# A change to a kernel

A Trainium2 kernel in raw Bass. Each change is traced through the code before it is run; then its result is given, and at the end why.

## The inputs

From the reference program:

~~~python
D_MODEL = 1024
BATCH = 1
SEQ = 512
DEPTH = 2
CHUNK = 64
N_A_LAYERS = DEPTH // 2
N_B_LAYERS = DEPTH - N_A_LAYERS
A_HEADS = 8
A_HEAD_K = 128
A_HEAD_V = 128
A_QK_WIDTH = A_HEADS * A_HEAD_K
A_V_WIDTH = A_HEADS * A_HEAD_V
A_CONV = 4
A_CONV_WIDTH = 2 * A_QK_WIDTH + A_V_WIDTH
A_IN_WIDTH = 2 * A_QK_WIDTH + 2 * A_V_WIDTH + 2 * A_HEADS
B_HEADS = 16
B_HEAD_DIM = 64
B_WIDTH = B_HEADS * B_HEAD_DIM
LEFT_CHUNKS = 8
BAND = (LEFT_CHUNKS + 1) * CHUNK
REL_CLIP = 256
FFN_DIM = 2816
FFN_CONV = 3
EPS = 1e-6
NEG_INF = -1e30
DEPTH_2 = 1
N_HEADS_SB = 8
HEAD_DIM_SB = 64
D_SB = N_HEADS_SB * HEAD_DIM_SB
N_GROUPS_SGU = 8
GROUP_DIM_SGU = 64
D_SGU = N_GROUPS_SGU * GROUP_DIM_SGU
SGU_CHUNK = 128
Q_BLOCK = 128
IN_WIDTHS = (D_SB, D_SB, D_SB, D_SB, D_SGU, D_SGU, D_SGU, D_MODEL, D_MODEL)
D_IN = 4 * D_SB + 3 * D_SGU + 2 * D_MODEL
_drawn_inputs = setup_inputs
def setup_inputs(seed=0):
    out = dict(first_inputs(seed))
    for name, value in second_inputs(seed + 1).items():
        if name != "x":
            out[name + "_2"] = value
    return out
def setup_inputs(seed=0):
    import zlib
    import numpy as np
    out = dict(_drawn_inputs(seed))
    spreads = {}
    factors = {'a_out_norm': 4.032,
     'kv_norm': 8.0,
     'b_norm': 8.0,
     'b_rel_bias': 5.647,
     'f_norm': 2.693,
     'f_conv_b': 5.509,
     'sgu_ln_g_2': 3.434,
     'sgu_ln_b_2': 3.077,
     'b_spatial_2': 2.938}
    for name, (base, spread) in spreads.items():
        noise = np.random.default_rng([zlib.crc32(name.encode()), seed]).standard_normal(out[name].shape)
        drawn = base * np.exp(spread * noise) if base else spread * noise
        out[name] = __import__('jax').numpy.asarray(drawn.astype(out[name].dtype))
    for name, factor in factors.items():
        out[name] = (out[name] * factor).astype(out[name].dtype)
    return out
~~~

## The kernel

This version passes the check below. Parts that the changes do not touch are left out, as marked.

~~~python
from contextlib import ExitStack
import concourse.bass as bass
from concourse import mybir
F32 = mybir.dt.float32
F32R = mybir.dt.float32r
ALU = mybir.AluOpType
ACT = mybir.ActivationFunctionType
AX_X = mybir.AxisListType.X
P = 128
S = 512
D = 1024
KD = D // P
NC = S // P
HA = 8
F = 2816
KF = F // P
KH = KF // 2
PAIRS = 8
SBP = 4
GPP = 4
EPS = 1e-6
NEG = -1e30
EXT = S - 1 + P
TRI = 10 * P
SEG = [6 * P, 3 * P, P, 0]
LEVELS = [2, 4, 8, 16, 32, 64]
C_ID, C_ONE, C_CUM, C_SUF, C_M1, C_INCL2, C_NEGD, C_LEV = 0, 1, 2, 3, 4, 5, 7, 8
NCONST = C_LEV + len(LEVELS)
G_A, G_KV, G_B, G_F, G_FIN, G_2, G_FIN2 = 0, 8, 16, 24, 40, 48, 56
V_ACONV = 64
V_FCONV = V_ACONV + 96
V_FBIAS = V_FCONV + 264
V_AOUT = V_FBIAS + 88
NVEC = V_AOUT + 1
FROM_ONE_DVE = ("biased", "gy_ready", "mg_lo_ready", "mg_ready", "mixed_read", "ob_lo_ready", "sk_o_ready")
FROM_ONE_ACT = ("at_o_read", "mg_hi_ready", "o_ln", "probT_ready")
class Stage:
    def __init__(self, n, bodies, kc, slots, first, landed, src):
        self.n, self.bodies, self.kc, self.slots = n, bodies, kc, slots
        self.first, self.landed, self.src = first, landed, src
        self.follow = None
    def number(self, i, j):
        return i * self.n + (self.first + j)
# ... lines 44 to 59 left out
ORDER = ["delta", "a_out", "up0", "down0", "attn", "b_out", "up1", "down1", "stick_z", "stick", "sgu", "merge", "out"]
def build(nc, xT, w8, w11, w_gates, consts, vecs, a_log, dt_bias, rel_flip, ln_gb, w_spat, b_spat, outT,
# ... lines 62 to 65 left out
    with ctx:
        top = [16512]
        LIMIT = 229344
        def sb(name, shape, dt=F32, at=None):
            size = 4
            for d in shape[1:]:
                size *= d
            size = (size + 31) // 32 * 32
            where = top[0] if at is None else at
            assert where + size <= LIMIT, (name, where + size - LIMIT)
            if at is None:
                top[0] = where + size
            return nc.alloc_sbuf_tensor_at(name, list(shape), dt, offset=where)
        class Region:
            def __init__(self, start):
                self.at = start
            def sb(self, name, shape, dt=F32):
                size = 4
                for d in shape[1:]:
                    size *= d
                t = sb(name, shape, dt, at=self.at)
                self.at += (size + 31) // 32 * 32
                return t
        made = {}
        def ev(name):
            if name not in made:
                made[name] = ctx.enter_context(nc.semaphore(name))
            return made[name]
# ... lines 94 to 205 left out
        acc = ctx.enter_context(nc.psum_tensor("acc", [P, 3, S], F32))
        pa = ctx.enter_context(nc.psum_tensor("pa", [P, 2, S], F32))
        pb = ctx.enter_context(nc.psum_tensor("pb", [P, S], F32))
        pc = ctx.enter_context(nc.psum_tensor("pc", [P, S], F32))
        pd = ctx.enter_context(nc.psum_tensor("pd", [P, S], F32))
        ext_dram = nc.dram_tensor("ext_dram", [2 * PAIRS, EXT], F32, kind="Internal").ap()
        bias_dram = nc.dram_tensor("bias_dram", [2 * PAIRS, P, S], F32, kind="Internal").ap()
        row_dram = nc.dram_tensor("row_dram", [2, HA * NC, P], F32, kind="Internal").ap()
# ... lines 214 to 218 left out
        acc_done, acc_free = ev("acc_done"), ev("acc_free")
        def raw(s, j):
            return wraw[:, j * KH * P:(j * KH + s.kc) * P]
        def split(s, j, part):
            room = 2 * KH if s.slots == 2 else 2 * KD
            at = (j % s.slots) * room + part * s.kc
            return wsplit[:, at * P:(at + s.kc) * P]
        for name, after in zip(stages, stages[1:]):
            if st[name].slots == st[after].slots:
                st[name].follow = st[after]
        def normed(k):
            return tmp[:, k % 4, :] if k % 4 < 2 else tmp_more[:, k % 4 - 2, :]
        def chunks(ap):
            return ap.rearrange("p (t q) -> p t q", t=NC)
        def over_chunks(ap):
            return ap.unsqueeze(1).to_broadcast([P, NC, P])
        def each(eng, count, body):
            if count > 1:
                with eng.Fori(0, count - 1) as i:
                    body(i, False)
            body(count - 1, True)
        def each_ahead(eng, count, body):
            with eng.Fori(0, count - 2) as i:
                body(i, 2)
            body(count - 2, 1)
            body(count - 1, 0)
# ... lines 245 to 255 left out
            def load(s, i, j):
                dram = w8 if s.kc == KD else w11
                sp.dma_start(raw(s, j), dram[i * s.n + (s.src + j), :, :]).then_inc(raw_landed[j], 16)
# ... lines 259 to 302 left out
            def load_rows(i):
                pool.dma_start(crow[:], row_src[0, i, :].partition_broadcast(P)).then_inc(ev("crow_landed"), 16)
                pool.dma_start(brow[:], row_src[1, i, :].partition_broadcast(P)).then_inc(ev("brow_landed"), 16)
# ... lines 306 to 313 left out
                def load_bias(i):
                    pool.dma_start(bias[:], bias_dram.rearrange("(i e) p x -> i p e x", e=2)[i, :, :, :]
                                   ).then_inc(ev("bias_landed"), 16)
# ... lines 317 to 331 left out
                def weights_of(i):
                    nc.gpsimd.tensor_copy(wcur[:], wsp[:].rearrange("p (i e) t -> p i e t", e=2)[:, i, :, :]
                                          ).then_inc(ev("wcur_ready"), 1)
# ... lines 335 to 339 left out
        def _(pe):
            mm = nc.tensor.matmul
            turn = nc.tensor.transpose
            def product(s, j, out, a, b, k0, k1, x_at=0, first=0, last=None):
                last = s.kc - 1 if last is None else last
                whi = split(s, j, 0).rearrange("p (k n) -> p k n", k=s.kc)
                wlo = split(s, j, 1).rearrange("p (k n) -> p k n", k=s.kc)
                for k in range(k0, k1):
                    mm(out, whi[:, k, :], a[:, x_at + k, :], start=(k == first), stop=False)
                    mm(out, whi[:, k, :], b[:, x_at + k, :], start=False, stop=False)
                    m = mm(out, wlo[:, k, :], a[:, x_at + k, :], start=False, stop=(k == last))
                return m
            def tile(s, i, j, a=xhi, b=xlo, k0=0, k1=KD):
                if k0 == 0:
                    pe.wait_ge(w_lo_ready, s.number(i, j) + 1)
                    if s.first >= 32 or not isinstance(i, int) or s.number(i, j) >= s.slots:
                        pe.wait_ge(acc_free, s.number(i, j) + 1 - s.slots)
                m = product(s, j, acc[:, j % s.slots, :], a, b, k0, k1)
                if k1 == KD:
                    m.then_inc(acc_done, 1)
            def norm(n):
                pe.wait_ge(ev("ssq_added"), KD * (n + 1))
                mm(pd[:], ones, ssq[:], start=True, stop=True).then_inc(ev("norm_sum"), 1)
            def opening(s, m, i=0, js=(0, 1), a=xhi, b=xlo):
                lag = 3
                for k in range(KD + (lag if len(js) > 1 else 0)):
                    if k < KD:
                        pe.wait_ge(ev("x_lo_ready"), KD * m + k + 1)
                        tile(s, i, js[0], a, b, k0=k, k1=k + 1)
                    if len(js) > 1 and k >= lag:
                        tile(s, i, js[1], a, b, k0=k - lag, k1=k - lag + 1)
            pe.wait_ge(ev("consts_landed"), 32)
# ... lines 372 to 395 left out
            NL = len(LEVELS)
            def qk_norms(i):
                pe.wait_ge(ev("qk_squared"), i + 1)
                mm(pa[:, 0, :], ones, sq[:, 0, :], start=True, stop=True)
                mm(pa[:, 1, :], ones, sq[:, 1, :], start=True, stop=True).then_inc(ev("qk_sums"), 1)
            def out_pieces(o, hi, lo, ready, count, done, upto):
                if done == 0:
                    pe.wait_ge(acc_free, o.first)
                    pe.wait_ge(ready, count)
                for c in range(done, upto):
                    j, k = c // (KD - 1), c % (KD - 1)
                    tile(o, 0, j, hi, lo, k0=k, k1=k + 1)
            def delta(i, last):
# ... lines 409 to 430 left out
                for n in range(NL):
# ... lines 432 to 447 left out
                    m.then_inc(ev("join_done"), 1)
                    if not last and n in (0, 1, 2, 3):
                        tile(s, i, 2 + (n + 1) // 3, k0=[2, 5, 0, 3][n], k1=[3, 6, 1, 4][n])
                pe.wait_ge(ev("tt_ready"), (i + 1) * (NL + 1))
# ... lines 452 to 477 left out
            def residual(name, a, b):
                s = st[name]
                pe.wait_ge(acc_free, s.first)
                for j in range(s.n):
                    tile(s, 0, j, a, b, k0=KD - 1 if name in ("a_out", "b_out") and j < 2 else 0)
                with pe.Fori(1, s.bodies) as i:
                    for j in range(s.n):
                        tile(s, i, j, a, b)
# ... lines 486 to 506 left out
            def pieces(s, i, done, upto, last_x=(xhi, xlo)):
                while done < upto:
                    j, k0 = done // KD, done % KD
                    k1 = min(KD, k0 + upto - done)
                    tile(s, i, j, *(last_x if j == 2 else (xhi, xlo)), k0=k0, k1=k1)
                    done += k1 - k0
            def attention():
# ... lines 514 to 517 left out
                ahead = [0, 2, 4, 7, 9, 11, 14, 16, 19, 22, 24, 24]
                def body(i, more):
                    pe.wait_ge(acc_free, s.number(i, 1) + 1)
                    pe.wait_ge(ev("probT_ready"), i * 8 + 1)
                    for t in range(NC):
                        m = turn(pb[:, t * P:t * P + P], at_v[:, t * P:t * P + P], ident)
                    m.then_inc(ev("at_v_turned"), 1)
                    pe.wait_ge(acc_free, s.number(i, 2) + 1)
                    pe.wait_ge(ev("at_o_read"), i + 1)
                    for step in range(8 + 3):
                        if step < 8:
                            u, e, b = step, step // 4, step % 4
                            c = slice(64 * e, 64 * e + 64)
                            pe.wait_ge(ev("biased"), (i * 8 + u - 1 if u >= 2 else i * 8) + 1)
                            mm(pa[:, u % 2, 0:(b + 1) * P], at_q[c, b * P:b * P + P], at_k[c, 0:(b + 1) * P],
                               start=True, stop=True).then_inc(ev("scores_done"), 1)
                        if more:
                            pieces(s, i + 1, ahead[step], ahead[step + 1], (xq_hi, xq_lo))
                        else:
                            out_pieces(st["b_out"], ob_hi, ob_lo, ev("ob_lo_ready"), PAIRS, [0, 1, 2, 4, 5, 6, 8, 9, 11, 12, 13][step],
                                       [1, 2, 4, 5, 6, 8, 9, 11, 12, 13, 14][step])
                        if 2 <= step < 10:
                            u, b = step - 2, (step - 2) % 4
                            pe.wait_ge(ev("prob_ready"), i * 8 + (u + 1))
                            if u >= 2:
                                pe.wait_ge(ev("probT_ready"), i * 8 + (u - 1) + 1)
                            else:
                                pe.wait_ge(ev("at_vt_ready"), i + 1)
                            for k in range(b + 1):
                                m = turn([pb, pc][u % 2][:, k * P:k * P + P], prob[:, u % 4, k * P:k * P + P], ident)
                            m.then_inc(ev("prob_turned"), 1)
                        if step >= 3:
                            u, e, b = step - 3, (step - 3) // 4, (step - 3) % 4
                            pe.wait_ge(ev("probT_ready"), i * 8 + (u + 1) + 1)
                            for k in range(b + 1):
                                m = mm(pd[64 * e:64 * e + 64, b * P:b * P + P], at_vt[:, k, 64 * e:64 * e + 64],
                                       probT[:, u % 2, k * P:k * P + P], start=(k == 0), stop=(k == b))
                            m.then_inc(ev("pv_done"), 1)
                each_ahead(pe, PAIRS, body)
            def stick():
                s = st["stick"]
                pe.wait_ge(acc_free, s.first)
                pieces(s, 0, 0, 3 * KD)
                ahead = [0, 2, 5, 8, 11, 13, 15, 17, 19, 20, 20]
                def fill(i, more, done, upto):
                    if more:
                        pieces(s, i + 1, done, upto)
                    else:
                        pieces(st["sgu"], 0, done, upto)
                def outputs(i, e):
                    pe.wait_ge(ev("sw_ready"), i * 8 + (4 * e + 4))
                    for k in range(NC):
                        m = mm(pd[64 * e:64 * e + 64, k * P:S], sk_vt[:, k, 64 * e:64 * e + 64],
                               sw[:, e, SEG[k]:SEG[k] + (4 - k) * P], start=(k == 0), stop=(k == 3))
                    return m
                def body(i, more):
                    pe.wait_ge(acc_free, s.number(i, 2) + 1)
                    for t in range(NC):
                        m = turn(pb[:, t * P:t * P + P], sk_v[:, t * P:t * P + P], ident)
                    m.then_inc(ev("sk_v_turned"), 1)
                    pe.wait_ge(ev("sk_o_ready"), i + 1)
                    for step in range(8 + 2):
                        if step < 8:
                            u, e, k = step, step // 4, 3 - step % 4
                            c = slice(64 * e, 64 * e + 64)
                            if u >= 2:
                                pe.wait_ge(ev("zs_ready"), i * 8 + (u - 1))
                            mm(pa[:, u % 2, 0:(4 - k) * P], sk_k[c, k * P:k * P + P], sk_q[c, k * P:S],
                               start=True, stop=True).then_inc(ev("logits_done"), 1)
                        fill(i, more, ahead[step], ahead[step + 1])
                        if step >= 2:
                            u, e, k = step - 2, (step - 2) // 4, 3 - (step - 2) % 4
                            out = [pb, pc][u % 2]
                            pe.wait_ge(ev("sp_ready"), i * 8 + (u + 1))
                            if u >= 2:
                                pe.wait_ge(ev("drest"), i * 8 + (u - 1))
                            else:
                                pe.wait_ge(ev("sk_vt_ready"), i + 1)
                            for kk in range(k, NC):
                                lhs = cst[:, C_SUF, :] if kk == k else ones
                                m = mm(out[:, (kk - k) * P:(4 - k) * P], lhs, sp[:, e, SEG[kk]:SEG[kk] + (4 - kk) * P],
                                       start=(kk == k), stop=(kk == 3))
                            m.then_inc(ev("suffix_done"), 1)
                        if step == 8:
                            outputs(i, 0)
                    fill(i, more, 20, 24)
                    outputs(i, 1).then_inc(ev("sk_o_done"), 1)
                each_ahead(pe, SBP, body)
            def gating():
                s = st["sgu"]
                pe.wait_ge(acc_free, s.first)
                def body(i, last):
                    pe.wait_ge(acc_free, s.number(i, 0) + 1)
                    for t in range(NC):
                        m = turn(pb[:, t * P:t * P + P], gv[:, t * P:t * P + P], ident)
                    m.then_inc(ev("gv_turned"), 1)
                    if last:
                        tile(st["merge"], 0, 0)
                        tile(st["merge"], 0, 1)
                    else:
                        pieces(s, i + 1, 0, 2 * KD)
                    pe.wait_ge(ev("vn_spatial_ready"), i + 1)
                    pe.wait_ge(ev("wcur_ready"), i + 1)
                    pe.wait_ge(ev("mixed_read"), i + 1)
                    for e in range(2):
                        for t in range(NC):
                            m = mm(pc[64 * e:64 * e + 64, t * P:t * P + P], xc[:, 2 * t + e, :], wcur[:, e, :],
                                   start=True, stop=True)
                    m.then_inc(ev("mixed"), 1)
                    if not last:
                        pieces(s, i + 1, 2 * KD, 3 * KD)
                each(pe, GPP, body)
            def merge():
                s = st["merge"]
                pe.wait_ge(acc_free, s.first)
                def both_up(i):
                    pe.wait_ge(w_lo_ready, s.number(i, 2) + 1)
                    pe.wait_ge(acc_free, s.number(i, 2) - 2)
                    product(s, 2, acc[:, 2, :], ya_hi, ya_lo, 0, 4, last=3)
                    product(s, 2, pa[:, 0, :], yb_hi, yb_lo, 4, 8, x_at=-4, first=4).then_inc(acc_done, 1)
# ... lines 638 to 682 left out
        def _(act):
            A = nc.scalar.activation
            tables = nc.scalar.preload_act_table_set
            def cast(s, i, j):
                act.wait_ge(raw_landed[j], i * 16 + 16 * (s.landed[j] + 1))
                A(split(s, j, 0), raw(s, j), ACT.Copy).then_inc(w_hi_ready, 1)
            def cast_ahead(s, i, j, last):
                act.wait_ge(acc_done, s.number(i, j) + 1)
                if j + s.slots < s.n:
                    cast(s, i, j + s.slots)
                elif not last:
                    cast(s, i + 1, j + s.slots - s.n)
                elif s.follow:
                    cast(s.follow, 0, j + s.slots - s.n)
            def open_stage(name, js=None):
                s = st[name]
                act.wait_ge(acc_done, s.first)
                for j in js or range(s.slots):
                    cast(s, 0, j)
            def cast_x(m, hi):
                for k in range(KD):
                    act.wait_ge(ev("xn_ready"), KD * m + k + 1)
                    A(hi[:, k, :], normed(k), ACT.Copy).then_inc(ev("x_hi_ready"), 1)
            def root(n):
                act.wait_ge(ev("norm_sum"), n + 1)
                A(rstd[:], pd[:], ACT.Ln, bias=eps_d, scale=1.0 / D).then_inc(ev("norm_ln"), 1)
                act.wait_ge(ev("norm_ln"), n + 1)
                A(rstd[:], rstd[:], ACT.Exp, scale=-0.5).then_inc(ev("rstd_ready"), 1)
# ... lines 711 to 738 left out
            def conv_newest(j, head):
                w = vec[:, V_ACONV + 32 * (j - 1):V_ACONV + 32 * j].rearrange("p (h t) -> p h t", t=4)
                A(ys[:, j - 1, :], acc[:, j % 2, :], ACT.Copy, scale=w[:, head, 3:4]).then_inc(ev("conv_newest"), 1)
            def silu(i, j):
                act.wait_ge(acc_free, s.number(i, j) + 1)
                A(ys[:, j - 1, :], ys[:, j - 1, :], ACT.Silu).then_inc(ev("qkv_silu"), 1)
            def square_qk(i):
                act.wait_ge(ev("qkv_silu"), i * 3 + 5)
                A(sq[:, 0, :], ys[:, 0, :], ACT.Square)
                A(sq[:, 1, :], ys[:, 1, :], ACT.Square).then_inc(ev("qk_squared"), 1)
# ... lines 749 to 765 left out
            def qk_norms(i):
                act.wait_ge(ev("qk_sums"), i + 1)
                A(rqk[:], pa[:], ACT.Ln, bias=eps_d).then_inc(ev("rqk_ln"), 1)
                act.wait_ge(ev("rqk_ln"), i + 1)
                A(rqk[:], rqk[:], ACT.Exp, scale=-0.5).then_inc(ev("rqk_ready"), 1)
            def decay(i):
                act.wait_ge(ev("dec_exponent"), i + 1)
                A(dec[:], dec[:], ACT.Exp).then_inc(ev("dec_ready"), 1)
            def delta(i, last, last_qkv=False):
# ... lines 775 to 778 left out
                else:
                    cast_ahead(s, i, 0, False)
                A(ys[:, 3, :], acc[:, 0, :], ACT.Copy).then_inc(acc_free, 1)
                act.wait_ge(ev("k_turned"), i + 1)
# ... lines 783 to 789 left out
                if not last:
                    cast_ahead(s, i, 1, False)
                    conv_newest(1, i + 1)
                    cast_ahead(s, i, 2, False)
                    conv_newest(2, i + 1)
                    tables("silu_and_others")
# ... lines 796 to 834 left out
                delta(i, False)
            delta(HA - 2, False, True)
            delta(HA - 1, True)
            def residual(name, n):
                s = st[name]
                per = s.n // (2 if s.kc == KH else 1)
                tables("natural_log_exp_and_others")
                def body(i, last):
                    for j in range(s.n):
                        end = last and j == s.n - 1
                        if not end:
                            cast_ahead(s, i, j, last)
                        if s.kc == KD or j % 2:
                            m = j if s.kc == KD else j // 2
                            act.wait_ge(acc_free, s.number(i, j) + 1)
                            A(tmp[:, m % 2, :], h[:, i * per + m, :], ACT.Square).then_inc(ev("h_squared"), 1)
                        if end:
                            cast_ahead(s, i, j, last)
                each(act, s.bodies, body)
            def ffn(layer, n):
                s = st[f"up{layer}"]
                w = vec[:, V_FCONV + 132 * layer:V_FCONV + 132 * layer + 132].rearrange("p (g f t) -> p g f t", g=2, t=3)
                wb = vec[:, V_FBIAS + 44 * layer:V_FBIAS + 44 * layer + 44].rearrange("p (g f a) -> p g f a", g=2, a=1)
                tables("silu_and_others")
                def body(i, last):
                    for j in range(4):
                        f, g = i * 2 + j // 2, j % 2
                        cast_ahead(s, i, j, last)
                        A(fy[:, j, :], acc[:, j % 2, :], ACT.Identity, scale=w[:, g, f, 2:3], bias=wb[:, g, f, :]
                          ).then_inc(ev("ffn_newest"), 1)
                        if g == 1:
                            act.wait_ge(acc_free, s.number(i, j - 1) + 1)
                            A(fy[:, j - 1, :], fy[:, j - 1, :], ACT.Silu).then_inc(ev("gate_silu"), 1)
                            act.wait_ge(ev("hid_ready"), f + (KF * layer + 1))
                            A(hid_hi[:, f, :], fy[:, j, :], ACT.Copy).then_inc(ev("hid_hi_ready"), 1)
                each(act, s.bodies, body)
                residual(f"down{layer}", n)
            def attention():
                s = st["attn"]
                for j in range(3):
                    cast_ahead(s, 0, j, False)
                def copy_kv(i):
                    act.wait_ge(acc_done, s.number(i, 1) + 1)
                    A(at_k[:], acc[:, 0, :], ACT.Copy).then_inc(acc_free, 1)
                    A(at_v[:], acc[:, 1, :], ACT.Copy).then_inc(acc_free, 1)
                def copy_q(i):
                    act.wait_ge(acc_done, s.number(i, 2) + 1)
                    A(at_q[:], acc[:, 2, :], ACT.Copy, scale=0.125).then_inc(acc_free, 1)
                copy_kv(0)
                copy_q(0)
                def body(i, more):
                    act.wait_ge(ev("at_v_turned"), i + 1)
                    A(at_vt[:].rearrange("p t q -> p (t q)"), pb[:], ACT.Copy).then_inc(ev("at_vt_ready"), 1)
                    for step in range(8 + 2):
                        if not more and step == 0:
                            open_stage("b_out")
                        if more and step in (4, 8):
                            cast_ahead(s, i + 1, step // 4 - 1, more == 1)
                        if more and step == 8:
                            act.wait_ge(ev("scores_done"), i * 8 + 8)
                            copy_kv(i + 1)
                        if step < 8:
                            u, w = step, (step % 4 + 1) * P
                            act.wait_ge(ev("scored"), i * 8 + (u + 1))
                            A(prob[:, u % 4, 0:w], prob[:, u % 4, 0:w], ACT.Exp, bias=nmax[:, u:u + 1],
                              accum_out=psum_[:, u:u + 1]).then_inc(ev("prob_exp"), 1)
                        if step >= 2:
                            u, w = step - 2, ((step - 2) % 4 + 1) * P
                            act.wait_ge(ev("prob_turned"), i * 8 + (u + 1))
                            if u >= 2:
                                act.wait_ge(ev("pv_done"), i * 8 + (u - 1))
                            A(probT[:, u % 2, 0:w], [pb, pc][u % 2][:, 0:w], ACT.Copy).then_inc(ev("probT_ready"), 1)
                    if more:
                        copy_q(i + 1)
                    act.wait_ge(ev("pv_done"), i * 8 + 8)
                    act.wait_ge(ev("ob_lo_ready"), i + 1)
                    A(at_o[:], pd[:], ACT.Copy).then_inc(ev("at_o_read"), 1)
                    act.wait_ge(ev("at_o_read"), i + 2)
                    A(ob_hi[:, i, :], at_o[:], ACT.Copy).then_inc(ev("ob_hi_ready"), 1)
                    if more:
                        cast_ahead(s, i + 1, 2, more == 1)
                each_ahead(act, PAIRS, body)
            def stick():
                s = st["stick"]
                tables("natural_log_exp_and_others")
                for j in range(3):
                    cast_ahead(s, 0, j, False)
                def copy_kv(i):
                    act.wait_ge(acc_done, s.number(i, 1) + 1)
                    A(sk_k[:], acc[:, 0, :], ACT.Copy).then_inc(acc_free, 1)
                    A(sk_v[:], acc[:, 1, :], ACT.Copy).then_inc(acc_free, 1)
                def copy_q(i):
                    act.wait_ge(acc_done, s.number(i, 2) + 1)
                    A(sk_q[:], acc[:, 2, :], ACT.Copy, scale=0.125).then_inc(acc_free, 1)
                copy_kv(0)
                copy_q(0)
                def body(i, more):
                    act.wait_ge(ev("sk_v_turned"), i + 1)
                    A(sk_vt[:].rearrange("p t q -> p (t q)"), pb[:], ACT.Copy).then_inc(ev("sk_vt_ready"), 1)
                    for step in range(8 + 3):
                        if more and step in (3, 7):
                            cast_ahead(s, i + 1, step // 3 - 1, more == 1)
                        if more and step == 8:
                            act.wait_ge(ev("logits_done"), i * 8 + 8)
                            copy_kv(i + 1)
                        if step < 8:
                            u, e, k = step, step // 4, 3 - step % 4
                            g = slice(SEG[k], SEG[k] + (4 - k) * P)
                            act.wait_ge(ev("logits_done"), i * 8 + (u + 1))
                            A(zs[:, e, g], pa[:, u % 2, 0:(4 - k) * P], ACT.Copy).then_inc(ev("zs_ready"), 1)
                        if 1 <= step < 9:
                            u, e, k = step - 1, (step - 1) // 4, 3 - (step - 1) % 4
                            g = slice(SEG[k], SEG[k] + (4 - k) * P)
                            act.wait_ge(ev("z_abs"), i * 8 + (u + 1))
                            A(sw[:, e, g], sw[:, e, g], ACT.Exp, scale=-1.0).then_inc(ev("z_exp"), 1)
                            act.wait_ge(ev("z_exp"), i * 8 + (u + 1))
                            A(sw[:, e, g], sw[:, e, g], ACT.Ln, bias=1.0).then_inc(ev("z_ln"), 1)
                        if step >= 3:
                            u, e, k = step - 3, (step - 3) // 4, 3 - (step - 3) % 4
                            g = slice(SEG[k], SEG[k] + (4 - k) * P)
                            act.wait_ge(ev("dmasked"), i * 8 + (u + 1))
                            A(sw[:, e, g], zs[:, e, g], ACT.Exp).then_inc(ev("sw_ready"), 1)
                    if more:
                        copy_q(i + 1)
                    act.wait_ge(ev("sk_o_ready"), i + 2)
                    A(ya_hi[:, i, :], sk_o[:], ACT.Copy).then_inc(ev("ya_hi_ready"), 1)
                    if more:
                        cast_ahead(s, i + 1, 2, more == 1)
                each_ahead(act, SBP, body)
            def gating():
                s = st["sgu"]
                def body(i, last):
                    tables("gelu_apprx_tanh_and_others")
                    cast_ahead(s, i, 0, last)
                    A(gv[:], acc[:, 0, :], ACT.Gelu_apprx_tanh).then_inc(acc_free, 1)
                    cast_ahead(s, i, 1, last)
                    cast_ahead(s, i, 2, last)
                    act.wait_ge(ev("gy_ready"), i + 1)
                    A(gu[:], acc[:, 1, :], ACT.Gelu_apprx_tanh).then_inc(acc_free, 1)
                    tables("silu_and_others")
                    A(gz[:], acc[:, 2, :], ACT.Silu).then_inc(acc_free, 1)
                    tables("natural_log_exp_and_others")
                    act.wait_ge(ev("var_ready"), i + 1)
                    A(var[:], var[:], ACT.Ln, bias=eps_d, scale=1.0 / 64).then_inc(ev("var_ln"), 1)
                    act.wait_ge(ev("var_ln"), i + 1)
                    A(var[:], var[:], ACT.Exp, scale=-0.5).then_inc(ev("rvar_ready"), 1)
                    act.wait_ge(ev("gy_ready"), i + 2)
                    A(yb_hi[:, i, :], gy[:], ACT.Copy).then_inc(ev("yb_hi_ready"), 1)
                each(act, GPP, body)
            def merge():
                s = st["merge"]
                tables("sigmoid_and_others")
                def body(i, last):
                    act.wait_ge(ev("mg_hi_ready"), i + 1)
                    act.wait_ge(ev("mg_ready"), i + 1)
                    cast_ahead(s, i, 0, last)
                    A(ga[:, 0, :], acc[:, 0, :], ACT.Sigmoid).then_inc(acc_free, 1)
                    cast_ahead(s, i, 1, last)
                    A(ga[:, 1, :], acc[:, 1, :], ACT.Sigmoid).then_inc(acc_free, 1)
                    cast_ahead(s, i, 2, last)
                    act.wait_ge(ev("mg_ready"), i + 2)
                    A(mg_hi[:, i, :], mg[:, 0, :], ACT.Copy).then_inc(ev("mg_hi_ready"), 1)
                each(act, s.bodies, body)
            n = 1
            if "a_out" in stages:
                residual("a_out", n)
            if "up0" in stages:
                root(n)
                cast_x(1, xhi)
                n += 1
                ffn(0, n)
            if "attn" in stages:
                open_stage("attn", (0, 1))
                root(n)
                open_stage("attn", (2,))
                cast_x(2, xhi)
                cast_x(3, xq_hi)
                n += 1
                attention()
# ... lines 1014 to 1020 left out
            if "stick" in stages:
# ... lines 1022 to 1032 left out
                for j in range(4):
                    cast_ahead(s, 0, j, True)
                    A(sk_z[:, j, :], acc[:, j % 2, :], ACT.Silu).then_inc(acc_free, 1)
                open_stage("stick")
# ... lines 1037 to 1046 left out
        def _(dve):
# ... lines 1048 to 1050 left out
            def low(s, i, j):
                dve.wait_ge(w_hi_ready, s.number(i, j) + 1)
                tt_(split(s, j, 1), raw(s, j), split(s, j, 0).bitcast(F32), ALU.subtract).then_inc(w_lo_ready, 1)
            def low_ahead(s, i, j, last):
                if j + s.slots < s.n:
                    low(s, i, j + s.slots)
                elif not last:
                    low(s, i + 1, j + s.slots - s.n)
                elif s.follow:
                    low(s.follow, 0, j + s.slots - s.n)
            def open_stage(name, js=None):
                s = st[name]
                for j in js or range(s.slots):
                    low(s, 0, j)
            def scale_x(n, m, gain, hi, lo):
                dve.wait_ge(ev("rstd_ready"), n + 1)
                for k in range(KD + 2):
                    if k < KD:
                        if m > 0 or k >= 4:
                            dve.wait_ge(ev("x_lo_ready"), KD * m + max(k - 3, 0))
                        stt(normed(k), h[:, k, :], vec[:, gain + k:gain + k + 1], rstd[:], ALU.mult, ALU.mult
                            ).then_inc(ev("xn_ready"), 1)
                    if k >= 2:
                        dve.wait_ge(ev("x_hi_ready"), KD * m + k - 1)
                        tt_(lo[:, k - 2, :], normed(k - 2), hi[:, k - 2, :].bitcast(F32), ALU.subtract
                            ).then_inc(ev("x_lo_ready"), 1)
            def clear_ssq(n):
                nc.vector.memset(ssq[:], 0.0).then_inc(ev("ssq_cleared"), 1)
                dve.wait_ge(ev("ssq_cleared"), n + 1)
# ... lines 1080 to 1113 left out
            def conv_older(i, j, head, taps=(1, 2, 3)):
                w = vec[:, V_ACONV + 32 * (j - 1):V_ACONV + 32 * j].rearrange("p (h t) -> p h t", t=4)
                if 1 in taps:
                    dve.wait_ge(ev("conv_newest"), i * 3 + (3 + j))
                for d in taps:
                    if d > 1:
                        dve.wait_ge(ev("conv_tap"), i * 6 + (6 + 2 * (j - 1) + d - 1))
                    x = stt(ys[:, j - 1, d:S], acc[:, j % 2, 0:S - d], w[:, head, 3 - d:4 - d], ys[:, j - 1, d:S],
                            ALU.mult, ALU.add)
                    x.then_inc(ev("conv_tap") if d < 3 else acc_free, 1)
# ... lines 1124 to 1139 left out
            NL = len(LEVELS)
# ... lines 1141 to 1165 left out
            def delta(i, last, last_qkv=False):
                def between(gap):
# ... lines 1168 to 1175 left out
                    if gap in (11, 12, 13):
                        conv_older(i, 3, i + 1, (gap - 10,))
                    if gap == 14 and not last_qkv:
                        low(s, i + 1, 1)
                if not last:
# ... lines 1181 to 1232 left out
            with dve.Fori(0, HA - 2) as i:
                delta(i, False)
            delta(HA - 2, False, True)
            delta(HA - 1, True)
            def residual(name, n):
                s = st[name]
                per = s.n // (2 if s.kc == KH else 1)
                clear_ssq(n)
                def body(i, last):
                    for j in range(s.n):
                        m = j if s.kc == KD else j // 2
                        if s.kc == KD or j % 2:
                            dve.wait_ge(acc_done, s.number(i, j) + 1)
                            tt_(h[:, i * per + m, :], h[:, i * per + m, :], acc[:, m % 2, :], ALU.add
                                ).then_inc(acc_free, 1 if s.kc == KD else 2)
                        end = last and j == s.n - 1
                        if not end:
                            low_ahead(s, i, j, last)
                        if s.kc == KD or j % 2:
                            dve.wait_ge(ev("h_squared"), i * per + (KD * n + m + 1))
                            dve.wait_ge(ev("ssq_added"), i * per + (KD * n + m))
                            tt_(ssq[:], ssq[:], tmp[:, m % 2, :], ALU.add).then_inc(ev("ssq_added"), 1)
                        if end:
                            low_ahead(s, i, j, last)
                each(dve, s.bodies, body)
            def ffn(layer, n):
                s = st[f"up{layer}"]
                w = vec[:, V_FCONV + 132 * layer:V_FCONV + 132 * layer + 132].rearrange("p (g f t) -> p g f t", g=2, t=3)
                def body(i, last):
                    for j in range(4):
                        f, g = i * 2 + j // 2, j % 2
                        low_ahead(s, i, j, last)
                        dve.wait_ge(ev("ffn_newest"), i * 4 + (2 * KF * layer + j + 1))
                        stt(fy[:, j, 1:S], acc[:, j % 2, 0:S - 1], w[:, g, f, 1:2], fy[:, j, 1:S], ALU.mult, ALU.add
                            ).then_inc(ev("ffn_tap"), 1)
                        dve.wait_ge(ev("ffn_tap"), i * 4 + (2 * KF * layer + j + 1))
                        stt(fy[:, j, 2:S], acc[:, j % 2, 0:S - 2], w[:, g, f, 0:1], fy[:, j, 2:S], ALU.mult, ALU.add
                            ).then_inc(acc_free, 1)
                        if g == 1:
                            dve.wait_ge(ev("gate_silu"), f + (KF * layer + 1))
                            dve.wait_ge(acc_free, s.number(i, j) + 1)
                            tt_(fy[:, j, :], fy[:, j, :], fy[:, j - 1, :], ALU.mult).then_inc(ev("hid_ready"), 1)
                            dve.wait_ge(ev("hid_hi_ready"), f + (KF * layer + 1))
                            tt_(hid_lo[:, f, :], fy[:, j, :], hid_hi[:, f, :].bitcast(F32), ALU.subtract
                                ).then_inc(ev("hid_lo_ready"), 1)
                each(dve, s.bodies, body)
                residual(f"down{layer}", n)
            def attention():
                s = st["attn"]
                for j in range(3):
                    low_ahead(s, 0, j, False)
                def body(i, more):
                    dve.wait_ge(ev("bias_landed"), i * 16 + 16)
                    for step in range(8 + 1):
                        if not more and step == 0:
                            open_stage("b_out")
                        if more and step in (4, 8):
                            low_ahead(s, i + 1, step // 4 - 1, more == 1)
                        if step < 8:
                            u, e, b = step, step // 4, step % 4
                            w = (b + 1) * P
                            dve.wait_ge(ev("scores_done"), i * 8 + (u + 1))
                            if u >= 4:
                                dve.wait_ge(ev("prob_turned"), i * 8 + (u - 3))
                            tt_(prob[:, u % 4, 0:w], pa[:, u % 2, 0:w], bias[:, e, S - w:S], ALU.add
                                ).then_inc(ev("biased"), 1)
                            dve.wait_ge(ev("biased"), i * 8 + (u + 1) + 1)
                            nc.vector.tensor_reduce(nmax[:, u:u + 1], prob[:, u % 4, 0:w], AX_X, ALU.max, negate=True
                                                    ).then_inc(ev("scored"), 1)
                        if step >= 1:
                            u, w = step - 1, ((step - 1) % 4 + 1) * P
                            dve.wait_ge(ev("prob_exp"), i * 8 + (u + 1))
                            nc.vector.reciprocal(psum_[:, u:u + 1], psum_[:, u:u + 1]).then_inc(ev("prob_rsum"), 1)
                            dve.wait_ge(ev("prob_rsum"), i * 8 + (u + 1))
                            ts_(prob[:, u % 4, 0:w], prob[:, u % 4, 0:w], psum_[:, u:u + 1], None, ALU.mult
                                ).then_inc(ev("prob_ready"), 1)
                    dve.wait_ge(ev("ob_hi_ready"), i + 1)
                    tt_(ob_lo[:, i, :], at_o[:], ob_hi[:, i, :].bitcast(F32), ALU.subtract).then_inc(ev("ob_lo_ready"), 1)
                    if more:
                        low_ahead(s, i + 1, 2, more == 1)
                each_ahead(dve, PAIRS, body)
            def stick():
                s = st["stick"]
                for j in range(3):
                    low_ahead(s, 0, j, False)
                def body(i, more):
                    for step in range(8 + 3):
                        if more and step in (4, 7):
                            low_ahead(s, i + 1, step // 3 - 1, more == 1)
                        if step < 8:
                            u, e, k = step, step // 4, 3 - step % 4
                            g = slice(SEG[k], SEG[k] + (4 - k) * P)
                            dve.wait_ge(ev("zs_ready"), i * 8 + (u + 1))
                            stt(sw[:, e, g], zs[:, e, g], -1.0, zs[:, e, g], ALU.mult, ALU.max).then_inc(ev("z_abs"), 1)
                        if 1 <= step < 9:
                            u, e, k = step - 1, (step - 1) // 4, 3 - (step - 1) % 4
                            g = slice(SEG[k], SEG[k] + (4 - k) * P)
                            dve.wait_ge(ev("z_ln"), i * 8 + (u + 1))
                            stt(sp[:, e, g], zs[:, e, g], 0.0, sw[:, e, g], ALU.max, ALU.add).then_inc(ev("sp_whole"), 1)
                            dve.wait_ge(ev("sp_whole"), i * 8 + (u + 1))
                            tt_(sp[:, e, SEG[k]:SEG[k] + P], sp[:, e, SEG[k]:SEG[k] + P], cst[:, C_INCL2, :], ALU.mult
                                ).then_inc(ev("sp_ready"), 1)
                        if step >= 3:
                            u, e, k = step - 3, (step - 3) // 4, 3 - (step - 3) % 4
                            g = slice(SEG[k], SEG[k] + (4 - k) * P)
                            dve.wait_ge(ev("suffix_done"), i * 8 + (u + 1))
                            tt_(zs[:, e, g], zs[:, e, g], [pb, pc][u % 2][:, 0:(4 - k) * P], ALU.subtract
                                ).then_inc(ev("drest"), 1)
                            dve.wait_ge(ev("drest"), i * 8 + (u + 1))
                            tt_(zs[:, e, SEG[k]:SEG[k] + P], zs[:, e, SEG[k]:SEG[k] + P], cst[:, C_NEGD, :], ALU.add
                                ).then_inc(ev("dmasked"), 1)
                    dve.wait_ge(ev("sk_o_done"), i + 1)
                    tt_(sk_o[:], pd[:], sk_z[:, i, :], ALU.mult).then_inc(ev("sk_o_ready"), 1)
                    dve.wait_ge(ev("ya_hi_ready"), i + 1)
                    tt_(ya_lo[:, i, :], sk_o[:], ya_hi[:, i, :].bitcast(F32), ALU.subtract).then_inc(ev("ya_lo_ready"), 1)
                    if more:
                        low_ahead(s, i + 1, 2, more == 1)
                each_ahead(dve, SBP, body)
            def gating():
                s = st["sgu"]
                def body(i, last):
                    for j in range(3):
                        low_ahead(s, i, j, last)
                    g8 = [P, 2 * NC, 64]
                    turned = pb[:].rearrange("p (g c) -> p g c", c=64)
                    dve.wait_ge(ev("gv_turned"), i + 1)
                    nc.vector.tensor_reduce(mu[:], turned, AX_X, ALU.add).then_inc(ev("vnorm_step"), 1)
                    dve.wait_ge(ev("vnorm_step"), i * 6 + 1)
                    ts_(mu[:], mu[:], 1.0 / 64, None, ALU.mult).then_inc(ev("vnorm_step"), 1)
                    dve.wait_ge(ev("vnorm_step"), i * 6 + 2)
                    tt_(xc[:], turned, mu[:].unsqueeze(2).to_broadcast(g8), ALU.subtract).then_inc(ev("vnorm_step"), 1)
                    dve.wait_ge(ev("vnorm_step"), i * 6 + 3)
                    tt_(xs2[:], xc[:], xc[:], ALU.mult).then_inc(ev("vnorm_step"), 1)
                    dve.wait_ge(ev("vnorm_step"), i * 6 + 4)
                    nc.vector.tensor_reduce(var[:], xs2[:], AX_X, ALU.add).then_inc(ev("var_ready"), 1)
                    dve.wait_ge(ev("rvar_ready"), i + 1)
                    tt_(xc[:], xc[:], var[:].unsqueeze(2).to_broadcast(g8), ALU.mult).then_inc(ev("vnorm_step"), 1)
                    dve.wait_ge(ev("lngb_landed"), 16)
                    x4 = xc[:].rearrange("p (t e) c -> p t (e c)", e=2)
                    dve.wait_ge(ev("vnorm_step"), i * 6 + 5)
                    tt_(x4, x4, over_chunks(lngb[:, 0, i, :]), ALU.mult).then_inc(ev("vnorm_step"), 1)
                    dve.wait_ge(ev("vnorm_step"), i * 6 + 6)
                    tt_(x4, x4, over_chunks(lngb[:, 1, i, :]), ALU.add).then_inc(ev("vn_spatial_ready"), 1)
                    dve.wait_ge(acc_free, s.number(i, 2) + 1)
                    tt_(gu[:], gu[:], gz[:], ALU.mult).then_inc(ev("uz_ready"), 1)
                    dve.wait_ge(ev("mixed"), i + 1)
                    dve.wait_ge(ev("bsp_landed"), 32)
                    tt_(chunks(gy[:]), chunks(pc[:]), over_chunks(bsp[:, i, :]), ALU.add).then_inc(ev("mixed_read"), 1)
                    dve.wait_ge(ev("mixed_read"), i + 2)
                    dve.wait_ge(ev("uz_ready"), i + 1)
                    tt_(gy[:], gy[:], gu[:], ALU.mult).then_inc(ev("gy_ready"), 1)
                    dve.wait_ge(ev("yb_hi_ready"), i + 1)
                    tt_(yb_lo[:, i, :], gy[:], yb_hi[:, i, :].bitcast(F32), ALU.subtract).then_inc(ev("yb_lo_ready"), 1)
                each(dve, GPP, body)
            def merge():
                s = st["merge"]
                def body(i, last):
                    low_ahead(s, i, 0, last)
                    low_ahead(s, i, 1, last)
                    dve.wait_ge(acc_done, s.number(i, 2) + 1)
                    dve.wait_ge(acc_free, s.number(i, 1) + 1)
                    dve.wait_ge(ev("mg_lo_ready"), i + 1)
                    tt_(mg[:, 1, :], pa[:, 0, :], ga[:, 1, :], ALU.mult).then_inc(ev("mg_b"), 1)
                    tt_(mg[:, 0, :], acc[:, 2, :], ga[:, 0, :], ALU.mult).then_inc(acc_free, 1)
                    dve.wait_ge(ev("mg_b"), i + 1)
                    dve.wait_ge(acc_free, s.number(i, 2) + 1)
                    tt_(mg[:, 0, :], mg[:, 0, :], mg[:, 1, :], ALU.add).then_inc(ev("mg_ready"), 1)
                    low_ahead(s, i, 2, last)
                    dve.wait_ge(ev("mg_hi_ready"), i + 2)
                    dve.wait_ge(ev("mg_ready"), i + 2)
                    tt_(mg_lo[:, i, :], mg[:, 0, :], mg_hi[:, i, :].bitcast(F32), ALU.subtract).then_inc(ev("mg_lo_ready"), 1)
# ... lines 1404 to 1424 left out
            if "stick" in stages:
# ... lines 1426 to 1439 left out
                for j in range(4):
                    low_ahead(s, 0, j, True)
                open_stage("stick")
                stick()
# ... lines 1444 to 1468 left out
def _tiles(np, w):
    k, n = w.shape
    return w.reshape(k // P, P, n // P, P).transpose(2, 1, 0, 3)
def kernel(**inputs):
# ... lines 1473 to 1483 left out
    def up(layer):
        t = _tiles(_np, a["f_w_up"][layer])
        return stack([t[:KF], t[KF:]], 1).reshape(2 * KF, P, KD, P)
# ... lines 1487 to 1528 left out
    args = [nc.dram_tensor(k, v.shape, _mybir.dt.from_np(v.dtype), kind="ExternalInput").ap() for k, v in arrays.items()]
    args.append(nc.dram_tensor("outT", [P, KD, S], F32, kind="ExternalOutput").ap())
# ... lines 1531 to 1534 left out
~~~

## The check

Each version is built for the chip and then run in the instruction-level simulator with its race detector on. The run must end, and the outputs must be finite and agree with the reference within bounds. A version can fail by a data race, a semaphore race, a deadlock, NaN or inf, wrong values, a read of memory that it has not written, or a refusal by the build. The simulator fills memory that was never written with NaN and refuses most reads of bytes that still belong to an earlier tile.

## Change 1, to the kernel above

~~~diff
--- before.py
+++ after.py
@@ -571,10 +571,11 @@
                                sw[:, e, SEG[k]:SEG[k] + (4 - k) * P], start=(k == 0), stop=(k == 3))
                     return m
                 def body(i, more):
-                    pe.wait_ge(acc_free, s.number(i, 2) + 1)
+                    pe.wait_ge(acc_free, s.number(i, 1) + 1)
                     for t in range(NC):
                         m = turn(pb[:, t * P:t * P + P], sk_v[:, t * P:t * P + P], ident)
                     m.then_inc(ev("sk_v_turned"), 1)
+                    pe.wait_ge(acc_free, s.number(i, 2) + 1)
                     pe.wait_ge(ev("sk_o_ready"), i + 1)
                     for step in range(8 + 2):
                         if step < 8:
@@ -888,11 +889,6 @@
                     for step in range(8 + 2):
                         if not more and step == 0:
                             open_stage("b_out")
-                        if more and step in (4, 8):
-                            cast_ahead(s, i + 1, step // 4 - 1, more == 1)
-                        if more and step == 8:
-                            act.wait_ge(ev("scores_done"), i * 8 + 8)
-                            copy_kv(i + 1)
                         if step < 8:
                             u, w = step, (step % 4 + 1) * P
                             act.wait_ge(ev("scored"), i * 8 + (u + 1))
@@ -904,6 +900,11 @@
                             if u >= 2:
                                 act.wait_ge(ev("pv_done"), i * 8 + (u - 1))
                             A(probT[:, u % 2, 0:w], [pb, pc][u % 2][:, 0:w], ACT.Copy).then_inc(ev("probT_ready"), 1)
+                        if more and step in (4, 8):
+                            cast_ahead(s, i + 1, step // 4 - 1, more == 1)
+                        if more and step == 8:
+                            act.wait_ge(ev("scores_done"), i * 8 + 8)
+                            copy_kv(i + 1)
                     if more:
                         copy_q(i + 1)
                     act.wait_ge(ev("pv_done"), i * 8 + 8)
@@ -932,11 +933,6 @@
                     act.wait_ge(ev("sk_v_turned"), i + 1)
                     A(sk_vt[:].rearrange("p t q -> p (t q)"), pb[:], ACT.Copy).then_inc(ev("sk_vt_ready"), 1)
                     for step in range(8 + 3):
-                        if more and step in (3, 7):
-                            cast_ahead(s, i + 1, step // 3 - 1, more == 1)
-                        if more and step == 8:
-                            act.wait_ge(ev("logits_done"), i * 8 + 8)
-                            copy_kv(i + 1)
                         if step < 8:
                             u, e, k = step, step // 4, 3 - step % 4
                             g = slice(SEG[k], SEG[k] + (4 - k) * P)
@@ -954,6 +950,11 @@
                             g = slice(SEG[k], SEG[k] + (4 - k) * P)
                             act.wait_ge(ev("dmasked"), i * 8 + (u + 1))
                             A(sw[:, e, g], zs[:, e, g], ACT.Exp).then_inc(ev("sw_ready"), 1)
+                        if more and step in (3, 7):
+                            cast_ahead(s, i + 1, step // 3 - 1, more == 1)
+                        if more and step == 8:
+                            act.wait_ge(ev("logits_done"), i * 8 + 8)
+                            copy_kv(i + 1)
                     if more:
                         copy_q(i + 1)
                     act.wait_ge(ev("sk_o_ready"), i + 2)
@@ -1286,8 +1287,6 @@
                     for step in range(8 + 1):
                         if not more and step == 0:
                             open_stage("b_out")
-                        if more and step in (4, 8):
-                            low_ahead(s, i + 1, step // 4 - 1, more == 1)
                         if step < 8:
                             u, e, b = step, step // 4, step % 4
                             w = (b + 1) * P
@@ -1306,6 +1305,8 @@
                             dve.wait_ge(ev("prob_rsum"), i * 8 + (u + 1))
                             ts_(prob[:, u % 4, 0:w], prob[:, u % 4, 0:w], psum_[:, u:u + 1], None, ALU.mult
                                 ).then_inc(ev("prob_ready"), 1)
+                        if more and step in (4, 8):
+                            low_ahead(s, i + 1, step // 4 - 1, more == 1)
                     dve.wait_ge(ev("ob_hi_ready"), i + 1)
                     tt_(ob_lo[:, i, :], at_o[:], ob_hi[:, i, :].bitcast(F32), ALU.subtract).then_inc(ev("ob_lo_ready"), 1)
                     if more:
@@ -1317,8 +1318,6 @@
                     low_ahead(s, 0, j, False)
                 def body(i, more):
                     for step in range(8 + 3):
-                        if more and step in (4, 7):
-                            low_ahead(s, i + 1, step // 3 - 1, more == 1)
                         if step < 8:
                             u, e, k = step, step // 4, 3 - step % 4
                             g = slice(SEG[k], SEG[k] + (4 - k) * P)
@@ -1341,6 +1340,8 @@
                             dve.wait_ge(ev("drest"), i * 8 + (u + 1))
                             tt_(zs[:, e, SEG[k]:SEG[k] + P], zs[:, e, SEG[k]:SEG[k] + P], cst[:, C_NEGD, :], ALU.add
                                 ).then_inc(ev("dmasked"), 1)
+                        if more and step in (4, 8):
+                            low_ahead(s, i + 1, step // 4 - 1, more == 1)
                     dve.wait_ge(ev("sk_o_done"), i + 1)
                     tt_(sk_o[:], pd[:], sk_z[:, i, :], ALU.mult).then_inc(ev("sk_o_ready"), 1)
                     dve.wait_ge(ev("ya_hi_ready"), i + 1)
~~~

### Trace

1. Hunks in order.
 - PE `stick.body`: the first wait drops from `acc_free, s.number(i, 2) + 1` to `s.number(i, 1) + 1`. The old wait moves below the four turns of `sk_v` into `pb`.
 - ACT `attention.body`: `cast_ahead` (steps 4, 8) and `copy_kv` (step 8) move from the head to the tail of the step. They touch `wsplit`, `acc` 0/1, `at_k`, `at_v`.
 - ACT `stick.body`: the same move for steps 3, 7 and 8, touching `sk_k`, `sk_v`.
 - DVE `attention.body`: `low_ahead` moves to the tail of steps 4 and 8.
 - DVE `stick.body`: `low_ahead` moves to the tail, and steps `(4, 7)` with `step // 3 - 1` become `(4, 8)` with `step // 4 - 1`.

2. Is `sk_v` written before the early turn? `copy_kv(i)` increments `acc_free` for `sk_k`, then for `sk_v`; `copy_q(i)` adds the third. With base B = `s.first`, i=0: B+1, B+2, B+3. The wait is for number(0,1)+1 = B+2, met only by the `sk_v` copy. At i=1 it is B+5 and at i=3 it is B+11, the same place. All three increments come from ACT, a strict FIFO by the Trainium skill's TensorE page, so no other increment can meet the value.

3. Does the early turn overwrite `pb` while the previous pair still reads it? The old wait implied `copy_q(i)`, after ACT's step 10; the new one implies only ACT's step 8 of body i-1. The DVE reads `pb` in `drest` for u=0,2,4,6. PE, however, ends body i-1 with `outputs(i, 1)`, which waits `sw_ready` at (i-1)*8+8. That increment follows `dmasked` for u=7, and the DVE issues that only after waiting for `drest` of u=7, whose count includes u=6. The read of `pb` has therefore finished. For body 0, `probT_ready` of all the attention units was already awaited inside attention, and ACT's older `pb` reads precede `copy_kv(0)`.

4. What else did the old wait protect? `sk_q` is read first by the logits matmul, below the relocated wait for B+3i+3. `sk_vt` is rewritten by ACT after `sk_v_turned`, and PE issues the turns after both `outputs`; the skill's PSUM page says MATMULs complete in program order. `pd` is still gated by `sk_o_ready`.

5. Can the moved ACT attention work deadlock? PE's `ahead` completes tile 0 (8 pieces) in step 3 (7 to 9) and tile 1 in step 6 (14 to 16).
 - ACT step 4: exp u=4 needs `scored` 5, which the DVE now does before its `low`. probT u=2 needs PE's turn in step 4, whose `prob_ready` 3 came from DVE step 3. The cast then needs tile 0, done in PE step 3. The DVE's `low` afterwards waits on that cast, and nothing the cast needs lies behind `low`.
 - ACT step 8: probT u=6 needs turn 7 and `pv_done` 5, from PE steps 8 and 7. The cast and copies need tile 1 (PE step 6) and `scores_done` 8 (PE step 7). PE step 9 waits for probT u=6 (now issued earlier); step 10 waits for u=7, in ACT step 9.

 No cycle is left. At more=0 the blocks do not run.

6. Are `at_k` and `at_v` overwritten safely? `scores_done` i*8+8 still stands before `copy_kv`, and `at_v_turned` was awaited at the body's start. Weight slots are still guarded by `acc_done` before the hi cast and `w_hi_ready` before the lo write.

7. Stick by hand. `ahead` ends tile 0 in PE step 2 (5 to 8) and tile 1 in step 6 (15 to 17).
 - ACT step 3: sw u=0 needs `dmasked` 1 from DVE step 3, which needs PE's suffix u=0 in step 2 and this step's zs and Ln, both issued before sw. The cast then finds tile 0 done.
 - ACT step 7: sw u=4 needs DVE step 7, suffix u=4 in PE step 6; the cast needs tile 1, same step.
 - ACT step 8: sw u=5 needs `dmasked` 6 from DVE step 8, ahead of the DVE's `low`. `copy_kv` needs `logits_done` 8, PE step 7.

8. New DVE indices: 4//4-1=0 and 8//4-1=1, so tiles 0, 1, then 2 at the body's end. This matches ACT's 3//3-1=0 and 7//3-1=1. DVE step 8 waits for the cast in ACT step 7. PE first uses those weights in the next body, and for i=SBP-2 (more=1) they follow to `sgu`. The SP load loop is left out, but the order in which `w_lo_ready` counts rise is unchanged.

9. No operand, shape or allocation is new. The riskiest new access is the early turn into `pb`; `pe.wait_ge(ev("sw_ready"), i * 8 + (4 * e + 4))` with e=1 in the previous body closes it. No fault was met, so a pass is forecast.

Verdict before the run: it passes the check (chance of passing: 94 in 100).

### Result

The version passed the check.

## Why change 1 passed

A near version deadlocked:

~~~text
DeadlockException: Deadlock detected!
simulate(): machine quiescent with 8 timeline(s) still parked — deadlock:
  Core 0: ACT waits for DVE, DVE waits for ACT.
  The program has branches, so an instruction said to be still to come may never run.
  Core 0: ACT is stuck at I-5113 (Activation, kernel.py:895): scored (Sem226) is 4 and must be >= 5. DVE I-7223 (TensorReduce, kernel.py:1301) adds 1 on each pass of its loop, and DVE is stuck in that loop at I-7261; 23 more instructions would add to it.
[cut]
~~~

From that version to this one:

~~~diff
--- before.py
+++ after.py
@@ -1288,6 +1288,4 @@
                         if not more and step == 0:
                             open_stage("b_out")
-                        if more and step in (4, 8):
-                            low_ahead(s, i + 1, step // 4 - 1, more == 1)
                         if step < 8:
                             u, e, b = step, step // 4, step % 4
@@ -1308,4 +1306,6 @@
                             ts_(prob[:, u % 4, 0:w], prob[:, u % 4, 0:w], psum_[:, u:u + 1], None, ALU.mult
                                 ).then_inc(ev("prob_ready"), 1)
+                        if more and step in (4, 8):
+                            low_ahead(s, i + 1, step // 4 - 1, more == 1)
                     dve.wait_ge(ev("ob_hi_ready"), i + 1)
                     tt_(ob_lo[:, i, :], at_o[:], ob_hi[:, i, :].bitcast(F32), ALU.subtract).then_inc(ev("ob_lo_ready"), 1)
~~~

The place most easily broken is step 4 of the attention body. On ACT, `cast_ahead` now stands behind exp u=4, which waits `act.wait_ge(ev("scored"), i * 8 + (u + 1))`, that is 5 in body 0. The DVE's `low_ahead` reaches `dve.wait_ge(w_hi_ready, s.number(i, j) + 1)`, met only by that cast. Here the DVE call stands at the step's tail, after the `tensor_reduce` that raises `scored` to 5, so the cast is reachable and the wait closes.

In the near version `low_ahead` stood at the head of step 4. The DVE needed the cast before producing score 5, and ACT needed score 5 before the cast. The message shows this: `scored` "is 4 and must be >= 5", and "ACT waits for DVE, DVE waits for ACT". I-7261 is likely the `w_hi_ready` wait in `low`; the cut message does not name it. The deciding rule is in-order issue per engine, with ACT and DVE strict FIFO by the skill's TensorE page.

In the passing kernel before the change, the cast also stood at the head of step 4, ahead of the exp. In stick, ACT casts at the tails of steps 3 and 7 and the DVE follows at the tails of 4 and 8, so no such loop forms.

On a chip. No chip run of this version is shown, and a pass in the simulator leaves that open.

The trace in hindsight. The forecast was right, and by the right cause. Step 5 decided it: exp u=4 needs `scored` 5, "which the DVE now does before its `low`", exactly the order the near version lacked. Recounted: attention tile 0 ends in PE step 3 (7 to 9), tile 1 in step 6 (14 to 16); stick tiles end in steps 2 (5 to 8) and 6 (15 to 17). Step 3's chain, `sw_ready` 8 to `dmasked` 8 to `drest` 8, holds for `pb`.

Step 8's "they follow to `sgu`" rests on stage definitions that are left out; step 8 itself named only the load loop as unseen. The pass settles, for the simulator, the doubts on `pb` reuse and on a wait cycle.

To carry over. When a producing step is moved behind a wait within one engine's loop step, check that the engine consuming it does not block on it before issuing whatever meets that wait. Count both engines' steps at the same unit number.
